# A change to a kernel

A Trainium2 kernel in Tile. Each change is traced through the code before it is run; then its result is given, and at the end why.

## The inputs

From the reference program:

~~~python
D_MODEL = 1024
BATCH = 1
SEQ = 1024
DEPTH = 1
HEAD_DIM = 64
FOX_HEADS = 8
NSA_HEADS = 8
NSA_KV_GROUPS = 2
NSA_REP = NSA_HEADS // NSA_KV_GROUPS
CMP_BLOCK = 32
CMP_STRIDE = 16
CMP_HIDDEN = 256
SLC_BLOCK = 64
SLC_TOPK = 16
WINDOW = 512
Q_BLOCK = 128
REL_BUCKETS = 32
REL_MAX_DIST = 128
D_FF = 4 * D_MODEL
RMS_EPS = 1e-6
NEG_INF = -1e30
FORCED_SCORE = 1e4
SCALE = HEAD_DIM ** -0.5
FOX_W = FOX_HEADS * HEAD_DIM
NSA_W = NSA_HEADS * HEAD_DIM
KV_W = NSA_KV_GROUPS * HEAD_DIM
IN_SPLITS = (FOX_W, FOX_W, FOX_W, FOX_HEADS,
             NSA_W, KV_W, KV_W, KV_W, KV_W, KV_W, KV_W, 3 * NSA_HEADS,
             D_MODEL, D_MODEL)
IN_WIDTH = sum(IN_SPLITS)
kernel_name = "hybrid_fox_nsa_gated_block"
_drawn_inputs = setup_inputs
def setup_inputs(seed: int = 0) -> dict:
    key = jax.random.key(seed)
    ks = jax.random.split(key, 20)
    def w(k, shape, fan_in):
        return jax.random.normal(k, shape, jnp.float32) * fan_in ** -0.5
    def gain(k, shape):
        return 1.0 + 0.05 * jax.random.normal(k, shape, jnp.float32)
    nrm = lambda k, shape: jax.random.normal(k, shape, jnp.float32)
    L = DEPTH
    return {
        "x": nrm(ks[0], (BATCH, SEQ, D_MODEL)),
        "rel_bias_table": 0.5 * nrm(ks[1], (REL_BUCKETS, NSA_HEADS)),
        "g_attn": gain(ks[2], (L, D_MODEL)),
        "w_in": w(ks[3], (L, D_MODEL, IN_WIDTH), D_MODEL),
        "b_forget": 3.0 + 0.5 * nrm(ks[4], (L, FOX_HEADS)),
        "cmp_pe_k": 0.5 * nrm(ks[5], (L, CMP_BLOCK, HEAD_DIM)),
        "cmp_w1_k": w(ks[6], (L, CMP_BLOCK * HEAD_DIM, CMP_HIDDEN), CMP_BLOCK * HEAD_DIM),
        "cmp_w2_k": w(ks[7], (L, CMP_HIDDEN, HEAD_DIM), CMP_HIDDEN),
        "cmp_pe_v": 0.5 * nrm(ks[8], (L, CMP_BLOCK, HEAD_DIM)),
        "cmp_w1_v": w(ks[9], (L, CMP_BLOCK * HEAD_DIM, CMP_HIDDEN), CMP_BLOCK * HEAD_DIM),
        "cmp_w2_v": w(ks[10], (L, CMP_HIDDEN, HEAD_DIM), CMP_HIDDEN),
        "w_br_fox": w(ks[11], (L, FOX_W, D_MODEL), FOX_W),
        "w_br_nsa": w(ks[12], (L, NSA_W, D_MODEL), NSA_W),
        "w_out": w(ks[13], (L, D_MODEL, D_MODEL), D_MODEL),
        "g_mlp": gain(ks[14], (L, D_MODEL)),
        "w_ff1": w(ks[15], (L, D_MODEL, D_FF), D_MODEL),
        "w_ff2": w(ks[16], (L, D_FF, D_MODEL), D_FF),
        "g_final": gain(ks[17], (D_MODEL,)),
    }
def setup_inputs(seed=0):
    import zlib
    import numpy as np
    out = dict(_drawn_inputs(seed))
    spreads = {}
    factors = {'g_attn': 3.498, 'cmp_pe_k': 7.772}
    for name, (base, spread) in spreads.items():
        noise = np.random.default_rng([zlib.crc32(name.encode()), seed]).standard_normal(out[name].shape)
        drawn = base * np.exp(spread * noise) if base else spread * noise
        out[name] = __import__('jax').numpy.asarray(drawn.astype(out[name].dtype))
    for name, factor in factors.items():
        out[name] = (out[name] * factor).astype(out[name].dtype)
    return out
~~~

## The kernel

This version passes the check below. Parts that the changes do not touch are left out, as marked.

~~~python
import math
from contextlib import ExitStack, nullcontext
import numpy as np
import concourse.bass as bass
import concourse.tile as tile
from concourse import mybir
from concourse.masks import make_identity
F32 = mybir.dt.float32
FR = mybir.dt.float32r
BF = mybir.dt.bfloat16
AF = mybir.ActivationFunctionType
OP = mybir.AluOpType
PSUM = bass.MemoryType.PSUM
DRAM = bass.MemoryType.DRAM
P = 128
T = 1024
D = 1024
NT = 8
H = 512
HD = 64
NH = 8
# ... lines 22 to 24 left out
CPAD = 64
# ... lines 26 to 28 left out
HUGE = 3.0e38
O_FQ, O_FK, O_FV, O_FL = 0, 512, 1024, 1536
O_NQ, O_KC, O_VC, O_KS, O_VS, O_KW, O_VW = 1544, 2056, 2184, 2312, 2440, 2568, 2696
O_NG, O_GA, O_GB = 2824, 2848, 3872
# ... lines 33 to 49 left out
class Steps:
    def __init__(self):
        self.steps, self.late, self.ws = [], [], []
    def add(self, cost, fn, w=None):
        if w is not None:
            self.ws.append((len(self.steps), w))
        self.steps.append((cost, fn))
        if cost:
            for e in self.late:
                e[0] -= cost
            while self.late and self.late[0][0] <= 0:
                _, c, f, w = self.late.pop(0)
                self.add(c, f, w)
    def after(self, wait, cost, fn, w=None):
        if self.late:
            wait = max(wait, self.late[-1][0])
        self.late.append([wait, cost, fn, w])
    def wait(self):
        return self.late[-1][0] if self.late else 0
    def flush(self):
        while self.late:
            _, c, f, w = self.late.pop(0)
            self.add(c, f, w)
def interleave(a, b, lead=1.0):
# ... lines 74 to 76 left out
    while i < len(a) or j < len(b):
        if j >= len(b) or (i < len(a) and ca / ta <= cb / tb * lead):
            ca += a[i][0]
            out.append(a[i])
            i += 1
        else:
            cb += b[j][0]
            out.append(b[j])
            j += 1
    return out
def run(steps):
    for _, f in steps:
# ... lines 89 to 94 stand in the diff
        self.w_in = a["w_in"]
        self.wq, self.seq, self.wpos, self.wloaded, self.wdone = [], [], {}, [], []
    def pools(self):
        tc, ctx = self.tc, self.ctx
        self.cp = ctx.enter_context(tc.tile_pool(name="const", bufs=1))
        self.small = ctx.enter_context(tc.tile_pool(name="small", bufs=2))
        self.dp = ctx.enter_context(tc.tile_pool(name="dram", bufs=1, space=DRAM))
        self.ps = ctx.enter_context(tc.tile_pool(name="ps", bufs=1, space=PSUM))
        self.wp = ctx.enter_context(tc.tile_pool(name="wp", bufs=2))
        self.big = ctx.enter_context(tc.tile_pool(name="big", bufs=4))
        self.accs = self.ps.tile([P, H], F32, tag="A", bufs=1, name="accs")
        self.an = 0
    def psS(self, name):
        return self.ps.tile([P, H], F32, tag="S", bufs=3, name=name)
    def psT(self, name):
# ... lines 110 to 113 left out
    def psP(self, name):
        return self.ps.tile([P, H], F32, tag="Pj", bufs=2, name=name)
    def mm(self, *a, **k):
        self.last = self.nc.tensor.matmul(*a, **k)
    def tr(self, *a, **k):
        self.last = self.nc.tensor.transpose(*a, **k)
    def wadd(self, parts, name, shape=(8, P), pool=None, gates=False, now=False):
        self.wq.append((parts, name, shape, pool, gates))
        if now:
            self.place(len(self.wq) - 1)
        return len(self.wq) - 1
    def place(self, w):
        if w not in self.wpos:
            self.wpos[w] = len(self.seq)
            self.seq.append(w)
    def commit(self, st):
        st.flush()
        for _, w in sorted(st.ws):
# ... lines 132 to 138 stand in the diff
            for sl, src in parts:
                self.nc.sync.dma_start(raw if sl is None else raw[:, :, sl], src)
            self.wloaded.append(raw)
    def wsplit(self, n):
        nc = self.nc
        while len(self.wdone) <= min(n, len(self.seq) - 1, self.wcap):
            m = len(self.wdone)
            _, name, shape, pool, gates = self.wq[self.seq[m]]
            raw = self.wloaded[m]
            if gates:
                st = self.wgate
                nc.scalar.copy(st[:, :, 0:32], raw)
                nc.vector.tensor_sub(st[:, :, 32:64], raw, st[:, :, 0:32].bitcast(F32))
                self.wdone.append((st, None))
                continue
            p, t, b = (pool() if callable(pool) else pool) or (self.wp, "w", self.SPL)
            th, tl = (t, t) if callable(pool) else (t + "h", t + "l")
            hi = p.tile([P, *shape], FR, tag=th, bufs=b, name=f"wh_{name}")
            lo = p.tile([P, *shape], FR, tag=tl, bufs=b, name=f"wl_{name}")
            nc.scalar.copy(hi, raw)
            nc.vector.tensor_sub(lo, raw, hi.bitcast(F32))
            self.wdone.append((hi, lo))
    RAW, SPL = 2, 3
    split = []
# ... lines 163 to 168 stand in the diff
        n = self.wpos[w]
        self.wload(n + 1)
        self.wsplit(n)
        self.wload(n + self.RAW)
        if ahead:
            if self.wq[w][1] in self.LATE and len(self.wdone) == n + 1:
                with self.tc.issue_after(self.split[1][0]), self.tc.issue_after(self.split[1][1]):
                    self.wsplit(n + 1)
            self.wsplit(n + 1)
            self.wload(n + 1 + self.RAW)
        return self.wdone[n]
    def wcols(self, c0, n=P):
        return self.w_in[:, c0:c0 + n].rearrange("(k p) c -> p k c", p=P)
# ... lines 182 to 187 left out
    def consts(self):
        nc, cp, a, tmp = self.nc, self.cp, self.a, self.att
        m = self.cmask = cp.tile([P, P], F32, name="cmask")
        nc.gpsimd.memset(m, 0.0)
        nc.gpsimd.affine_select(out=m, in_=m, compare_op=OP.is_ge, fill=BIG, base=0,
# ... lines 193 to 195 left out
        nc.gpsimd.affine_select(out=self.rv, in_=self.rv, compare_op=OP.is_ge, fill=0.0, base=-31,
                                pattern=[[0, 1]], channel_multiplier=1)
        rows = tmp.tile([32, P], F32, tag="ot", bufs=3, name="rows")
        nc.sync.dma_start(rows[0:16], a["cmp_pe_k"].rearrange("l (t s) d -> (l t) (s d)", s=2))
        nc.sync.dma_start(rows[16:32], a["cmp_pe_v"].rearrange("l (t s) d -> (l t) (s d)", s=2))
        pt = self.psA("rowsT")
        self.tr(pt[:, 0:32], rows, self.idn[:32, :32])
# ... lines 203 to 206 left out
    def rstd(self, xt, junk, name):
# ... lines 208 to 211 left out
        nc.scalar.activation(s, ss, AF.Sqrt, scale=1.0 / D, bias=self.eps)
        v = sp.tile([P, 1], F32, tag="v", name="v_" + name)
        nc.vector.tensor_scalar(v, ss, 1.0 / D, EPS, op0=OP.mult, op1=OP.add)
        return self.newton(s, v, name)
    def newton(self, s, v, name):
# ... lines 217 to 220 left out
        nc.vector.scalar_tensor_tensor(t, y, v, y, OP.mult, OP.mult)
        nc.vector.tensor_scalar(t, t, -0.5, 1.5, op0=OP.mult, op1=OP.add)
# ... lines 223 to 225 left out
    def big_tile(self, name, dtype=FR):
        return self.big.tile([P, 8, H], dtype, tag="big", name=name)
    def norm(self, x, y, g, junk, name):
        r = self.rstd(x, junk, name)
        for c in range(2):
            cs = slice(c * H, c * H + H)
            self.normed = self.nc.vector.scalar_tensor_tensor(y[c], x[:, cs], r, g[c], OP.mult, OP.mult).ins
    def turn_tile(self, y, half, j, name, psf=None):
        nc = self.nc
        hi, lo = self.hT[half]
# ... lines 236 to 244 left out
    def proj(self, st, n, half, name, done, psf=None, parts=1):
# ... lines 246 to 248 left out
        def part(q, i):
            hi, lo = self.wget(n, name not in self.LATE or half > 0 or i >= 4)
# ... lines 251 to 253 left out
            hh, hl = self.hT[half]
            ops = ((hi, hh), (hi, hl), (lo, hh)) if parts > 1 else ((lo, hh), (hi, hl), (hi, hh))
            mm = [(w, h, k) for w, h in ops for k in range(8)]
# ... lines 257 to 265 left out
    def proj_half(self, st, n, half, name, done, psf=None):
# ... lines 267 to 270 left out
    def phase_a(self, qs):
        nc, tc, x, fp = self.nc, self.tc, self.a["x"], self.att
        self.hT = [(self.big_tile(f"hTh{h}"), self.big_tile(f"hTl{h}")) for h in range(2)]
# ... lines 274 to 278 left out
        wz = fp.tile([P, H], BF, tag="vt", bufs=self.VT, name="wz")
        nc.vector.memset(wz, 0.0)
        xts = []
        def load(i):
            if i % 2 == 0:
                self.xt = fp.tile([P, 2, T], F32, tag="K", bufs=4, name=f"x_{i // 2}")
            nc.sync.dma_start(self.xt[:, i % 2], x[i * P:(i + 1) * P, :])
            xts.append(self.xt[:, i % 2])
        wps = self.psP("wps")
        for _ in range(self.WARM):
# ... lines 289 to 295 left out
        self.wgate = self.wp.tile([P, 8, P], FR, tag="wh", bufs=self.SPL, name="wh_g")
# ... lines 297 to 306 left out
        def split(steps, at):
            tot, c, k, out = sum(c for c, _ in steps), 0.0, 0, [[]]
            for e in steps:
                if k < len(at) and c >= at[k] * tot:
                    k += 1
                    out.append([])
                out[-1].append(e)
                c += e[0]
            return out
# ... lines 316 to 429 left out
        for half in range(2):
# ... lines 431 to 440 left out
        tb, oh, far = tmp[0:32, 0:NH], tmp[0:32, 8:138], tmp[0:32, 256:384]
# ... lines 442 to 450 left out
        u = fp.tile([8, 2048], F32, tag="V", bufs=2, name="u")
# ... lines 452 to 471 left out
    def q_pair(self, st, c0, name, out, bufs, psf=None):
        nc = self.nc
        n = self.wadd([(None, self.wcols(c0))], name)
        def done(half, ps):
            if half == 0:
                out["q"] = [self.att.tile([P, T], FR, tag="Q", bufs=bufs, name=f"Q{name}_{j}") for j in range(2)]
            c = slice(half * H, half * H + H)
            for j, q in enumerate(out["q"]):
                own = slice(64 * j, 64 * j + 64)
                oth = slice(64 - 64 * j, 128 - 64 * j)
                nc.scalar.activation(q[own, c], ps[own], AF.Copy, scale=-SCALE)
                nc.vector.scalar_tensor_tensor(q[oth, c], ps[own], -SCALE, q[own, c].bitcast(F32),
                                               OP.mult, OP.subtract)
        for half in range(2):
            self.proj_half(st, n, half, name, lambda ps, half=half: done(half, ps), psf)
    def k_pair(self, st, parts, name, alloc, late=None):
# ... lines 488 to 490 left out
        def done(half, ps):
            if half == 0:
                box["k"] = alloc()
            c = slice(half * H, half * H + H)
            for j, (kk, ll) in enumerate(box["k"]):
                own = slice(64 * j, 64 * j + 64)
                oth = slice(64 - 64 * j, 128 - 64 * j)
                nc.scalar.copy(kk[own, c], ps[own])
                nc.scalar.copy(kk[oth, c], ps[own])
                nc.vector.tensor_sub(ll[own, c], ps[own], kk[own, c].bitcast(F32))
                nc.gpsimd.tensor_scalar(ll[oth, c], ll[own, c].bitcast(F32), 1.0, 1.0, op0=OP.mult, op1=OP.mult)
        for half in range(2):
# ... lines 503 to 509 left out
    def v_pair(self, st, parts, name, out, bufs, psf=None, pool=None):
# ... lines 511 to 513 left out
        def done(half, ps):
            if half == 0:
                out["v"] = self.att.tile([P, NT, 2, P], FR, tag="V", bufs=bufs, name=f"V{name}")
            vt = self.att.tile([P, H], F32, tag="vt", bufs=self.VT, name=f"vt{name}{half}")
            nc.scalar.copy(vt, ps)
            box[half] = vt
# ... lines 520 to 528 left out
        for half in range(2):
# ... lines 530 to 534 left out
    def compress(self, st, c0, w1, w2, pecol, name, last):
# ... lines 536 to 540 left out
        def done(half, ps):
            if half == 0:
                box["eb"] = self.att.tile([P, 2, T], F32, tag="K", bufs=4, name=f"e_{name}")
                box["e"] = box["eb"][:, 0].rearrange("p (g m) -> p g m", g=2)
            pv = ps.rearrange("p (m s) -> p m s", s=2)
            for g in range(2):
                for s in range(2):
                    nc.scalar.copy(box["e"][64 * s:64 * s + 64, g, half * 256:half * 256 + 256],
                                   pv[64 * g:64 * g + 64, :, s])
# ... lines 550 to 592 left out
        for half in range(2):
            self.proj_half(st, n, half, name, lambda ps, half=half: done(half, ps))
        s1 = st[-1]
        s1.after(0, 0, lambda: blocks(0))
        for r in range(4):
            s1.after(s1.wait() + self.CW[0], 12 * 110, lambda r=r: mats(r), ns[r])
        s1.after(s1.wait() + self.CW[1], 2 * TR, turn)
        s1.after(s1.wait() + self.CW[1], 8 * 60, lambda: last(*box["hw"]))
# ... lines 601 to 635 left out
        def done(half, ps):
            s = self.att.tile([P, H], F32, tag="vt", bufs=self.VT, name=f"sg{c0}_{f}{half}")
            nc.scalar.activation(s, ps, AF.Tanh, scale=0.5)
            nc.gpsimd.tensor_scalar(s, s, 0.5, 0.5, op0=OP.mult, op1=OP.add)
            nc.sync.dma_start(dst[f * P:(f + 1) * P, half * H:(half + 1) * H], s)
        for half in range(2):
# ... lines 642 to 680 left out
        for x, (p, nm, _) in enumerate(rows):
# ... lines 682 to 684 left out
        for x, (p, _, gate) in enumerate(rows):
            self.scaled = nc.gpsimd.tensor_scalar(p, p, r[:, x:x + 1], 1.0 if gate is None else gate,
                                                  op0=OP.mult, op1=OP.mult).ins
    def turn(self, blocks, dst, name, fold=False):
# ... lines 689 to 702 left out
        src = pt[:, 0:n]
        if len(th.shape) == 3:
            src = src.rearrange("p (a b) -> p a b", b=th.shape[2])
        two = nc.scalar.copy(th, src).ins, nc.vector.tensor_sub(tl, src, th.bitcast(F32)).ins
        self.split = self.split + [two] * (len(self.split) < 2)
# ... lines 708 to 716 left out
        rows = slice(64 * js[0], 64 * js[-1] + 64)
# ... lines 718 to 720 left out
        on, c = self.on[q0 // H], slice(q0 % H, q0 % H + 256)
# ... lines 722 to 729 left out
        return self.att.tile([P, T], F32, tag="P1", bufs=2, name=name)
    def pv(self, chunks, acc_name, done, whole=False):
# ... lines 732 to 755 left out
        steps = []
# ... lines 757 to 772 left out
        rows, s1 = {}, []
# ... lines 774 to 802 left out
        blk = lambda x, t: rows[x][:, t * P:(t + 1) * P]
# ... lines 804 to 816 left out
        dst = self.of_d[h * HD:(h + 1) * HD, :]
        s2 = self.pv(chunks, f"f{h}_{g}", lambda acc: self.finish(acc, (j,), dst, g * 256, f"f{h}_{g}"))
        return s1, s2
    def nsa_unit(self, p, g, qf, ksf, kwf, vf):
        nc = self.nc
        g_ = p // 2
        rows, s1 = {}, []
# ... lines 824 to 838 left out
        def row(kind, j, x, w, tag, nm):
            if (kind, j, x) not in rows:
                rows[kind, j, x] = self.att.tile([P, w], F32, tag=tag, bufs=2, name=nm)
            return rows[kind, j, x]
        s1.append((0, load_bias))
        for j in range(2):
            h = 2 * p + j
            for x, i in enumerate((a, b)):
# ... lines 847 to 857 left out
                near = 0 if n <= H else min(e - CPAD for _, e in self.pieces(CPAD + n) if e - CPAD >= n - H)
                spans = [(0, CPAD, "c", lambda i=i, j=j: rows["wc"][:, j, 56 - 8 * i:56 - 8 * i + CPAD], dc)]
                if near:
                    spans.append((CPAD, CPAD + near, "s",
                                  lambda near=near, h=h: self.farb[:, h:h + 1].to_broadcast([P, near]), dp))
# ... lines 863 to 881 left out
        of = lambda x: (lambda acc: acc.rearrange("p (j x q) -> p j x q", j=2, x=2)[:, :, x])
        two = lambda t: t.rearrange("p (j q) -> p j q", j=2)
# ... lines 884 to 901 left out
        dst = None if (p, g) in self.KEEP else self.on_d[p * P:(p + 1) * P, :]
        s2 = self.pv(chunks, f"n{p}_{g}", lambda acc: self.finish(acc, (0, 1), dst, g * 256, f"n{p}_{g}"), True)
        return s1, s2
    KEEP = (3, 1), (3, 2)
    gorder = (3, 0, 2, 1)
    norder = (0, 3, 1, 2)
    def order(self, p):
        return self.norder
    LAT = 2000.0
    def attend(self, units, feed, holds=(), calls={}):
        cum = [0.0]
        for c, _ in feed:
# ... lines 914 to 923 left out
        def rate():
            done, lo, hi = cum[self.fed], 0.0, 1e9
            for t, kind, c in bounds:
                slope = (c - done) / max(t - self.att_ns, 500.0)
                if kind == 0 and c > done:
                    if slope > hi:
                        return hi
                    lo = max(lo, slope)
                elif kind == 1 and c >= done and t > self.att_ns:
                    if slope < lo:
                        return lo
                    hi = min(hi, slope)
# ... lines 936 to 953 left out
        def emit(steps):
            for e in steps:
# ... lines 956 to 961 left out
                if c:
                    trail.append((self.att_ns, self.last.ins))
                    self.ends = self.ends[-11:] + [self.last.ins]
                self.owed += c * rate()
                while free() and self.owed >= 0.5 * (cum[self.fed + 1] - cum[self.fed]):
                    one()
        prev, mark = [], 0.0
        for self.unit, (s1, s2, k) in enumerate(units + [([], [], len(feed))]):
            while self.fed < k:
# ... lines 971 to 973 left out
            while prev and free() and self.att_ns + cum[self.fed] - mark < (self.LAT if self.unit > 1 else self.LAT1):
                one()
            both = interleave(s1, prev, self.LEAD)
            at = max([i for i, x in enumerate(both) if any(x is y for y in s1)], default=-1) + 1
# ... lines 978 to 988 left out
    def attention(self):
# ... lines 990 to 994 left out
        def fox_qkv(st, p):
            out = {}
            def alloc():
                kt = [self.att.tile([P, 2, T], FR, tag="K", bufs=4, name=f"Kf{p}_{j}") for j in range(2)]
                out["k"] = [(x[:, 0], x[:, 1]) for x in kt]
                return out["k"]
            psf = self.psS if len(st) == 4 else None
            self.k_pair(st, [(None, self.wcols(O_FK + p * P))], f"fk{p}", alloc)
            self.q_pair(st, O_FQ + p * P, f"fq{p}", out, 4, psf)
            self.v_pair(st, [(None, self.wcols(O_FV + p * P))], f"fv{p}", out, 2, psf,
                        (lambda: (self.att, "PT", self.PTB)) if psf else None)
            return out
        qs4, f1 = [Steps() for _ in range(4)], Steps()
        self.early = {n: lambda: (self.att, "Q", 4) for n in ("fq0", "fv0")}
        self.gates(qs4)
        pairs = [fox_qkv(qs4, 0)]
        for st in qs4:
            self.commit(st)
        gl = [(O_GA, f, self.ga_d) for f in range(8)] + [(O_GB, f, self.gb_d) for f in range(8)]
        dl, holds = [0], []
        for p in range(1, 4):
            holds.append((len(f1.steps), 8 * (p - 1)))
            pairs.append(fox_qkv((f1,), p))
            f1.flush()
            dl.append(len(f1.steps))
# ... lines 1020 to 1026 stand in the diff
            out = kvs[g]
            def alloc():
                kst = self.att.tile([P, 2, CPAD + T], FR, tag="KS", bufs=1, name=f"ks{g}")
                kwt = self.att.tile([P, 2, T], FR, tag="KW", bufs=1, name=f"kw{g}")
                for x in range(2):
                    nc.gpsimd.tensor_scalar(kst[:, x, 0:CPAD], self.kcmp[:, g, x, :].bitcast(F32), 1.0, 1.0,
                                            op0=OP.mult, op1=OP.mult)
                out["ks"] = (kst[:, 0], kst[:, 1])
                out["kw"] = (kwt[:, 0], kwt[:, 1])
                return [(kst[:, 0, CPAD:], kst[:, 1, CPAD:]), out["kw"]]
            self.k_pair((st,), two(g, O_KS, O_KW), f"nk{g}", alloc, late)
        def nsa_v(st, g):
            self.v_pair((st,), two(g, O_VS, O_VW), f"nv{g}", kvs[g], 2)
        def nsa_q(st, p):
            out = {}
# ... lines 1042 to 1050 stand in the diff
        while len(gl) > self.NGATE:
            self.branch_gate((f2,), *gl.pop(0))
        nsa_v(f2, 1)
        nsa_q(f2, 2)
        f2.flush()
        late = []
        holds2.append((len(f2.steps), 7))
        nsa_k(f2, 1, late)
        f2.flush()
        for g in self.norder:
            due.append(late[g > 1])
        holds2.append((late[0] - 1, 8))
        nsa_q(f2, 3)
        f2.flush()
        due += [len(f2.steps)] * 4
        while len(gl) > self.HALVES:
            self.branch_gate((f2,), *gl.pop(0))
        fa, fb = Steps(), Steps()
        while gl:
            self.branch_gate((fa, fb), *gl.pop(0))
        f2.flush()
        base = len(f2.steps)
        f2.ws += [(base + i, w) for i, w in fa.ws]
        f2.steps += fa.steps
        f2.add(0, self.load_of)
        base = len(f2.steps)
        f2.ws += [(base + i, w) for i, w in fb.ws]
        f2.steps += fb.steps
        holds2.append((len(f2.steps), 9))
        f2.add(0, lambda: self.load_on(()))
        due[14] = len(f2.steps)
        base = len(f2.steps)
        self.branch_fox(f2)
        for n, at in enumerate(self.ON):
            at += base
            f2.ws = [(i + (i >= at), w) for i, w in f2.ws]
            f2.steps.insert(at, (0, lambda n=n: self.load_on((n,))))
        holds2.append((at, 13))
        self.commit(f2)
        self.commit(f2)
        with tc.tile_pool(name="fox", bufs=2) as fp:
            self.att = fp
            self.phase_a([st.steps for st in qs4])
            with tc.issue_after(self.turned[1]), tc.issue_after(self.last.ins):
                u = self.rel_tables()
            for q, st in enumerate(qs4[2:]):
                if q:
                    with tc.issue_after(self.logs):
                        self.rel_table_y(u)
                for n, (_, f) in enumerate(st.steps):
                    with tc.issue_after(self.last.ins) if n else nullcontext():
                        f()
                self.wcap = 1 << 30
            units = []
            for h in range(NH):
                o, j = pairs[h // 2], h % 2
                for g in self.gorder:
                    units.append((*self.fox_unit(h, g, lambda o=o, j=j: o["q"][j], lambda o=o, j=j: o["k"][j],
                                                 lambda o=o: o["v"]), dl[h // 2]))
# ... lines 1110 to 1118 stand in the diff
                for g in self.order(p):
                    units.append((*self.nsa_unit(p, g, lambda j, o=o: o["q"][j], lambda kv=kv: kv["ks"],
                                                 lambda kv=kv: kv["kw"], lambda kv=kv: kv["v"]), due[len(units)]))
            self.WS, self.WV = 1.0, 1.0
            tail, k = 0.0, len(f2.steps)
            while tail < self.LEAVE:
                k -= 1
# ... lines 1126 to 1133 stand in the diff
    ON3 = 16
    FILL = {(2, 0): -9, (2, 1): -7, (3, 0): -5, (3, 1): -4}
    FST = 6
    def load_o(self, tiles, src, js, name):
        nc = self.nc
        for j in js:
            for half, t in enumerate(tiles):
                c = slice(0, H)
                if name == "on" and j == 3:
                    c = (slice(0, 256), slice(256, H))[half]
                raw = self.att.tile([P, H], F32, tag="vt", bufs=self.VT, name=f"or{name}{half}{j}")
                nc.sync.dma_start(raw[:, c], src[j * P:(j + 1) * P, half * H + c.start:half * H + c.stop])
                nc.scalar.copy(t[:, j, c], raw[:, c])
                nc.gpsimd.tensor_sub(t[:, 4 + j, c], raw[:, c], t[:, j, c].bitcast(F32))
# ... lines 1148 to 1151 left out
    def branch(self, st, wa, stage, name, of, done, wide=False):
        nc = self.nc
        ns = [self.wadd([(None, wa[:, f2 * 256:f2 * 256 + 256].rearrange("(k p) c -> p k c", p=P))],
                        f"br{name}{f2}", shape=(4, 256)) for f2 in range(4)]
        order = [(f, half) for f in range(8) for half in range(2)]
        if wide:
            order = [(f, half) for fs in (range(6), range(6, 8)) for half in (0, 1) for f in fs]
        for x, (f, half) in enumerate(order):
            n, fx, box = ns[f // 2], f % 2, {}
            def part(i, f=f, fx=fx, half=half, n=n, box=box, x=x):
                at = self.FILL.get((x, i), -1)
                with (self.tc.issue_after(self.ends[at]) if wide and x > 1 else nullcontext()):
                    part_(i, f, fx, half, n, box, x)
            def part_(i, f, fx, half, n, box, x):
                hi, lo = self.wget(n)
                if i == 0:
                    box["sg"] = stage(f, half)
                    psf = self.psS if wide and x % 5 > 1 else self.psP
                    box["ps"] = psf(f"br{name}{f}{half}")
                o = of()[half]
                mm = [(w, k + d) for ks in ((0, 1, 2), (3,)) for w, d in ((lo, 0), (hi, 4), (hi, 0))
                      for k in ks]
                for m in range(6 * i, 6 * i + 6):
                    w, k = mm[m]
                    self.mm(box["ps"], w[:, k % 4, fx * P:(fx + 1) * P], o[:, k],
                                     start=m == 0, stop=m == 11)
                if i == 1:
                    done(f, half, box["ps"], box["sg"])
            for i in range(2):
                st.add(6 * MM, lambda i=i, part=part: part(i), n)
    def branch_fox(self, st):
        nc = self.nc
        def done(f, half, ps, sg):
            nc.vector.tensor_mul(sg, ps, sg)
            nc.sync.dma_start(self.ga_d[f * P:(f + 1) * P, half * H:(half + 1) * H], sg)
# ... lines 1187 to 1189 left out
                sg = self.att.tile([P, H], F32, tag="vt", bufs=self.VT, name=f"msf{f}{half}")
# ... lines 1191 to 1198 left out
        self.of = [self.big_tile(f"of{half}") for half in range(2)]
        self.load_o(self.of, self.of_d, range(4), "of")
    def merge(self):
# ... lines 1202 to 1206 left out
        xp = self.o4 = self.ctx.enter_context(tc.tile_pool(name="o4", bufs=8))
# ... lines 1208 to 1210 left out
        def done(f, half, ps, sg):
            sg, pf = sg
            nc.vector.tensor_mul(sg, ps, sg)
            nc.vector.tensor_add(sg, sg, pf)
            if mrg[half] is None:
                mrg[half] = (hx_tile(f"mh{half}") if half else self.big_tile("mh0"), hx_tile(f"ml{half}"))
            th, tl = (t[:, f] for t in mrg[half])
            nc.scalar.copy(th, sg)
            nc.vector.tensor_sub(tl, sg, th.bitcast(F32))
# ... lines 1220 to 1244 left out
        def wpart(acc, xx, w, k0, t, first, last):
            hi, lo = self.wget(w)
# ... lines 1247 to 1251 left out
        def x1_done(i, ch, acc):
# ... lines 1253 to 1256 left out
            if ch == 1:
                nc.sync.dma_start(self.x1_d[i * P:(i + 1) * P, :], x)
                junk = dest("t1" if th else "b11", j, self.big_tile, whole=True)
                r = self.rstd(x.rearrange("p (a b) -> p a b", b=P), junk, f"m{i}")
                for c in range(2):
                    cs = slice(c * H, c * H + H)
                    nc.vector.scalar_tensor_tensor(x[:, cs], x[:, cs], r, gm[:, cs], OP.mult, OP.mult)
                ys[i] = [x[:, 0:H], x[:, H:D]]
        def wout(r):
# ... lines 1266 to 1268 left out
            def part(n, i):
                u, ch = blocks[n]
                mine = [x for x in range(8) if blocks[x][1] == ch]
                first, last = n == mine[0], n == mine[-1]
# ... lines 1273 to 1287 left out
        V = self.hv = {}
# ... lines 1289 to 1293 left out
        def dest(key, j, alloc, whole=False):
# ... lines 1295 to 1298 left out
        def split(key, j, src, alloc):
            hi, lo = dest(key, j, alloc)
            nc.scalar.copy(hi, src)
            self.tlast = nc.vector.tensor_sub(lo, src, hi.bitcast(F32)).ins
        def first_half(j, c):
            pv = turned(ys[j], c, f"m{j}")
            hi, lo = dest("b21" if c else "b11", j, self.big_tile)
# ... lines 1306 to 1312 left out
        def second_half(j, c):
            pv = turned(ys[4 + j], c, f"m{4 + j}")
            t1 = q(odd[:, j % 2])
            if c == 0:
                nc.vector.tensor_sub(t1, pv, bf[j][:, 0:4, :])
                split("t1", j, t1, self.big_tile)
                return
            two = xp.tile([P, 2, H], F32, tag="o", name=f"bt_{j}")
            b22, t2 = q(two[:, 0]), q(two[:, 1])
            nc.scalar.copy(b22, pv)
            nc.vector.tensor_sub(t2, b22, t1)
            split("t2", j, t2, self.big_tile)
            nc.vector.tensor_sub(t1, t2, bf[j][:, 0:4, :])
            split("t3", j, t1, hx_tile)
            nc.vector.tensor_sub(t2, bf[j][:, 4:8, :], t2)
            rest.append(lambda: (split("b22", j, b22, hx_tile), split("t4", j, t2, hx_tile)))
        rest = []
        def placed(at, extra, steps):
            for n, (c, f) in sorted([*zip(at, extra), *enumerate(steps)], key=lambda x: x[0]):
                if c:
                    with tc.issue_after(self.last.ins), tc.high_priority(offset=0 if n == int(n) else self.TP):
# ... lines 1334 to 1338 left out
        run(wout(0))
        self.wload(self.wpos[wo[1, *self.WO[1][-1]]])
# ... lines 1341 to 1353 left out
        done, self.defer = self.defer, None
        for u in range(self.LEADU):
            done[u, 0]()
        for u in range(self.LEADU):
            done[u, 1]()
            rest[u]()
    WOT = (0, 1, 4, 5), (2, 3), (6, 7)
    WO = ([(u, ch) for ch in range(2) for u in range(4)],
          [(3, 1), (2, 1), (3, 0), (2, 0), (1, 1), (1, 0), (0, 0), (0, 1)],
          [(0, 1), (0, 0), (1, 0), (1, 1), (2, 0), (2, 1), (3, 0), (3, 1)])
    AT1 = (6.1, 7.1, 8.1, 9.1, 10.1, 11.1)
    AT2 = (1.1, 3.1, 8.1, 9.1, 11.1, 12.1, 11.2, 13.2)
    AT3 = (12.1, 13.1, 14.1, 15.1, 13.2)
# ... lines 1367 to 1372 stand in the diff
    GROUP_OF = (0, 0, 1, 1, 2, 2, 3)
    def ff1_prepare(self):
        self.hid_d = self.dp.tile([self.NU, 7, P, H], F32, name="hid_d")
        self.raw1, self.wop, self.uns = {}, {}, {}
    def raw_half(self, u, x):
        if (u, x) not in self.raw1:
            if (u, x) == (1, 1):
                t = self.o4.tile([P, 8, P], F32, tag="p", bufs=2, name="w1_11")
            else:
# ... lines 1382 to 1386 left out
    def wsplit1(self, u, g):
# ... lines 1388 to 1392 left out
        if g == 0:
            src = self.raw_half(u, 0)
        elif g == 3:
            src = self.raw_half(u, 1)[:, 4:8]
        else:
            src = self.wsum(u)[g - 1]
        hi = self.wp.tile([P, n, P], FR, tag="wh", bufs=self.SPL, name=f"w1h{u}{g}")
        lo = self.wp.tile([P, n, P], FR, tag="wl", bufs=self.SPL, name=f"w1l{u}{g}")
        nc.scalar.copy(hi, src)
        nc.vector.tensor_sub(lo, src, hi.bitcast(F32))
        self.wop[u, g] = {k: (hi[:, 4 * i:4 * i + 4], lo[:, 4 * i:4 * i + 4]) for i, k in enumerate(keys)}
    def wsum(self, u):
        if u not in self.uns or "sums" not in self.uns[u]:
            e = self.nc.gpsimd if u > 1 else self.nc.vector
            a, b = self.raw_half(u, 0), self.raw_half(u, 1)
            p, q = (self.wp.tile([P, 8, P], F32, tag="wr", bufs=self.RAW, name=f"ss{x}_{u}") for x in range(2))
            with self.tc.issue_after(self.tlast) if u == 1 else nullcontext():
# ... lines 1410 to 1413 left out
            self.uns.setdefault(u, {})["sums"] = p, q
        return self.uns[u]["sums"]
    def ff1(self, u, i):
        wk, hk, bank = self.FIRST[i]
        U = self.uns.setdefault(u, {})
        def part(x):
            self.wsplit1(u, self.GROUP_OF[i])
            wh, wl = self.wop[u, self.GROUP_OF[i]][wk]
            h = self.hv[hk]
            fresh = x == 0 and i in (0, 1, 3)
            if fresh:
                alloc = {(2, 1): self.psX, (3, 0): self.psT, (3, 1): self.psT}
                U[bank] = alloc.get((u, i), self.psS if bank == "X" else self.psP)(f"f{bank}{u}{i}")
            w, hh = ((wl, h[:, 0:4]), (wh, h[:, 4:8]), (wh, h[:, 0:4]))[x]
            last = x == 2 and i in (1, 5, 6)
            for k in range(4):
                self.mm(U[bank], w[:, k, :], hh[:, k, :], start=fresh and k == 0, stop=last and k == 3,
                        skip_group_check=True)
# ... lines 1432 to 1440 left out
    def ff1_done(self, u, i):
        nc, fp, U = self.nc, self.o4, self.uns[u]
        def hq(n):
            both = ("h11", "h21"), ("h22", "s1"), ("s2", "s4"), ("s3", "h12")
            x, y = next(x for x in both if n in x)
            for v, w in both if u == self.NU - 1 else ((x, y),):
                if v + w not in U:
                    U[v + w] = fp.tile([P, 2, H], F32, tag="o", name=f"{v}{w}_{u}")
            U[n] = U[x + y][:, int(n == y)]
            return U[n]
        def out(n):
            nc.sync.dma_start(self.hid_d[u, self.HOPS.index(n)], U[n])
        def act(c, src=None):
            nc.scalar.activation(c, c if src is None else src, AF.Relu)
            nc.scalar.activation(c, c, AF.Square)
        def add(n, bank):
# ... lines 1457 to 1475 left out
            add_to("s1", nc.vector.tensor_add, "h21", "h22")
# ... lines 1477 to 1481 left out
            add_to("s4", nc.vector.tensor_sub, "h12", "s2")
    def hidden(self):
        order = [(u, i) for u in range(self.LEADU) for i in range(2, 7)]
        order += [(u, i) for u in range(self.LEADU, self.NU) for i in range(7)]
        need = [(u, self.GROUP_OF[i]) for u, i in order]
        gs = [g for n, g in enumerate(need) if n == 0 or need[n - 1] != g]
# ... lines 1488 to 1496 left out
    SECOND = (("h11", "w11", "X", (0, 0)), ("s1", "t1", "Z", (1, 1)), ("s2", "t2", "X", (0, 1)),
              ("s3", "t3", "X", (1, 1)), ("h22", "t4", "X", (1, 0)), ("s4", "w22", "Z", (0, 1)),
              ("h12", "w21", "W", (0, 0)))
    G = 4
    def output(self):
        nc, a, G = self.nc, self.a, self.G
# ... lines 1503 to 1505 left out
        W, ops, banks, box = {}, {}, {}, {"n": 0}
        def quadrant(c, k):
            x, y = int(k[1]) - 1, int(k[2]) - 1
            src = a["w_ff2"][c * G * 256:(c + 1) * G * 256, y * H:(y + 1) * H]
            return src.rearrange("(u x p) c -> x p u c", x=2, p=P)[x]
        def load(c, k):
            if c < nch and (c, k) not in W:
                W[c, k] = []
                for q in range(G // 2):
                    tag, b = ("p", 2) if k == "w12" else ("o", 8)
                    t = self.o4.tile([P, 2, H], F32, tag=tag, bufs=b, name=f"{k}_{c}{q}")
                    nc.sync.dma_start(t, quadrant(c, k)[:, 2 * q:2 * q + 2])
                    W[c, k].append(t)
# ... lines 1519 to 1534 left out
        def operand(name, parts):
# ... lines 1536 to 1538 left out
            for q in range(G // 2):
                s = slice(2 * q, 2 * q + 2)
                src = parts(q)
# ... lines 1542 to 1544 left out
        def prep(n):
# ... lines 1546 to 1548 left out
            hk, wk = self.SECOND[i][:2]
# ... lines 1550 to 1553 left out
            if n == 0:
                src = quadrant(c, wk)
# ... lines 1556 to 1560 left out
        two = [self.psT, self.psT, self.psP, self.psP]
# ... lines 1562 to 1629 left out
            x = self.wp.tile([P, D], F32, tag=tag, bufs=self.RAW if tag == "wr" else self.SPL, name=f"x2_{i}")
# ... lines 1631 to 1696 left out
~~~

## The check

Each version is built for the chip and then run in the instruction-level simulator with its race detector on. The run must end, and the outputs must be finite and agree with the reference within bounds. A version can fail by a data race, a semaphore race, a deadlock, NaN or inf, wrong values, a read of memory that it has not written, or a refusal by the build. The simulator fills memory that was never written with NaN and refuses most reads of bytes that still belong to an earlier tile. Tile gives a tile its slot at its first write; tiles of one tag take their slots in the order in which the code first writes them, while other ready work may be reordered; a deadlock over slots is found when the kernel is built.

## Change 1, to the kernel above

~~~diff
--- before.py
+++ after.py
@@ -89,6 +89,11 @@
         f()
 MM = 216.0
 TR = 108.0
+class Homes:
+    def __init__(self, near, far, tags):
+        self.near, self.far, self.tags = near, far, tags
+    def tile(self, shape, dtype, tag, **k):
+        return (self.near if tag in self.tags else self.far).tile(shape, dtype, tag=tag, **k)
 class Kernel:
     def __init__(self, ctx, tc, a, out):
         self.ctx, self.tc, self.nc, self.a, self.out = ctx, tc, tc.nc, a, out
@@ -132,7 +137,7 @@
             self.place(w)
         return st.steps
     def wload(self, n):
-        while len(self.wloaded) <= min(n, len(self.seq) - 1):
+        while len(self.wloaded) <= min(n, len(self.seq) - 1, self.lcap):
             parts, name, shape, _, gates = self.wq[self.seq[len(self.wloaded)]]
             p, t, b = self.early.get(name, lambda: (self.wp, "wr", self.RAW))()
             raw = p.tile([P, 8, 32] if gates else [P, *shape], F32, tag=t, bufs=b, name=f"wr_{name}")
@@ -163,6 +168,7 @@
     LATE = ("fq1",)
     early = {}
     wcap = 3
+    lcap = 1 << 30
     VT, VTN = 2, 3
     PTB = 4
     def wget(self, w, ahead=True):
@@ -1020,7 +1026,8 @@
         holds.append((len(f1.steps), 24))
         self.compress_kv((f1,), lambda: self.branch_gate((f1,), *gl.pop(0)))
         self.commit(f1)
-        f0, f2, kvs, qs = Steps(), Steps(), [{}, {}], []
+        gu = [(gl.pop(0), gl.pop(0)) for _ in range(self.GU)]
+        f0, f0q, f2, kvs, qs = Steps(), Steps(), Steps(), [{}, {}], []
         two = lambda g, c0, c1: [(slice(0, HD), self.wcols(c0 + g * HD, HD)),
                                  (slice(HD, P), self.wcols(c1 + g * HD, HD))]
         def nsa_k(st, g, late=None):
@@ -1042,9 +1049,11 @@
             self.q_pair((st,), O_NQ + p * P, f"nq{p}", out, 4, None if p else self.psS)
             qs.append(out)
         nsa_k(f0, 0)
-        nsa_q(f0, 0)
         nsa_v(f0, 0)
         self.commit(f0)
+        lcap = len(self.seq) - 1
+        nsa_q(f0q, 0)
+        self.commit(f0q)
         nsa_q(f2, 1)
         f2.flush()
         due, holds2 = [0] * 4 + [len(f2.steps)] * 4, []
@@ -1110,9 +1119,16 @@
             self.DM = {k: 6000.0 for k in dl[2:3]}
             self.attend(units, f1.steps, holds)
             self.DM = {}
-        with tc.tile_pool(name="nsa", bufs=2) as np_:
+        with tc.tile_pool(name="nsa", bufs=2) as np_, ExitStack() as ctx_pool:
             self.att, self.VT, self.PTB = np_, self.VTN, 3
-            run(f0.steps)
+            self.lcap = self.wcap = lcap
+            with tc.tile_pool(name="sums", bufs=1) as sp_:
+                run(f0.steps)
+                self.h_sums(sp_)
+                self.gate_pairs(gu, sp_)
+            far = ctx_pool.enter_context(tc.tile_pool(name="rows", bufs=2))
+            self.att = Homes(np_, far, ("KS", "KW", "Q", "V", "vt"))
+            run(f0q.steps)
             units = []
             for p in range(NH // 2):
                 o, kv = qs[p], kvs[p // 2]
@@ -1126,8 +1142,9 @@
                 tail += f2.steps[k][0]
             self.attend(units, f2.steps[:k], holds2, {self.ON3: lambda: self.load_on((3,))})
             run(f2.steps[k:])
+    GU = 6
     NGATE = 7
-    HALVES = 3
+    HALVES = 2
     CW = 3000, 2000
     LEAVE = 7000.0
     ON = 9, 17, 25
@@ -1367,6 +1384,133 @@
     TP = 0
     LEADU = 4
     NU = NFF // 2
+    PAIR_OF = (0, 0, 1, 2, 3, 1, 3)
+    def h_sums(self, pool):
+        nc = self.nc
+        V, GP = nc.vector, nc.gpsimd
+        (h0, l0), (h1, l1) = self.hT
+        blk = lambda t, n: t[:, 4 * n:4 * n + 4]
+        B = {"b11": (blk(h0, 0), blk(l0, 0)), "b21": (blk(h0, 1), blk(l0, 1)),
+             "b12": (blk(h1, 0), blk(l1, 0)), "b22": (blk(h1, 1), blk(l1, 1))}
+        for k in ("t1", "t2", "t3", "t4"):
+            B[k] = tuple(pool.tile([P, 4, H], FR, tag=k + x, name=f"h{k}{x}") for x in "hl")
+        self.hb = B
+        f = lambda k, x, s: B[k][x][:, s].bitcast(F32)
+        cs = [slice(2 * c, 2 * c + 2) for c in range(2)]
+        def split(k, s):
+            nc.scalar.copy(B[k][0][:, s], f(k, 1, s))
+            V.tensor_sub(B[k][1][:, s], f(k, 1, s), f(k, 0, s))
+        for s in cs:
+            t1, t2, t3, t4 = (f(k, 1, s) for k in ("t1", "t2", "t3", "t4"))
+            GP.tensor_sub(t3, f("b22", 0, s), f("b12", 0, s))
+            GP.tensor_add(t3, t3, f("b22", 1, s))
+            GP.tensor_sub(t3, t3, f("b12", 1, s))
+            V.tensor_sub(t1, f("b12", 0, s), f("b11", 0, s))
+            V.tensor_add(t1, t1, f("b12", 1, s))
+            V.tensor_sub(t1, t1, f("b11", 1, s))
+            V.tensor_sub(t2, f("b22", 0, s), t1)
+            V.tensor_add(t2, t2, f("b22", 1, s))
+            V.tensor_sub(t4, f("b21", 0, s), t2)
+            split("t2", s)
+        for s in cs:
+            split("t1", s)
+        for s in cs:
+            GP.tensor_add(f("t4", 1, s), f("t4", 1, s), f("b21", 1, s))
+            split("t3", s)
+        for s in cs:
+            split("t4", s)
+    def gate_pairs(self, units, pool):
+        nc, V = self.nc, self.nc.vector
+        raws, ops, U = {}, {}, [{} for _ in units]
+        def load(u):
+            if u >= len(units) or u in raws:
+                return
+            raws[u] = []
+            for x, (c0, f, _) in enumerate(units[u]):
+                p, tag, b = (self.att, "Q", 4) if u % 2 else (self.wp, "wr", self.RAW)
+                t = p.tile([P, 8, P], F32, tag=tag, bufs=b, name=f"gp{u}{x}")
+                nc.sync.dma_start(t, self.wcols(c0 + f * P))
+                raws[u].append(t)
+        def split(u, g):
+            if (u, g) in ops:
+                return
+            if g:
+                split(u, 0)
+            a, b = raws[u]
+            if g and "s1" not in U[u]:
+                s = U[u]["s1"] = pool.tile([P, 4, P], F32, tag="s1", name=f"gs{u}")
+                V.tensor_add(s, b[:, 0:4], b[:, 4:8])
+                V.tensor_sub(b[:, 0:4], a[:, 0:4], b[:, 0:4])
+                V.tensor_sub(a[:, 0:4], s, a[:, 0:4])
+                V.tensor_sub(a[:, 4:8], a[:, 4:8], a[:, 0:4])
+            src = (a, a, U[u].get("s1"), b)[g]
+            n = 4 if g == 2 else 8
+            hi = self.wp.tile([P, n, P], FR, tag="wh", bufs=self.SPL, name=f"gph{u}{g}")
+            lo = self.wp.tile([P, n, P], FR, tag="wl", bufs=self.SPL, name=f"gpl{u}{g}")
+            nc.scalar.copy(hi, src)
+            V.tensor_sub(lo, src, hi.bitcast(F32))
+            ops[u, g] = hi, lo
+        def out(t, u, x, half):
+            _, f, dst = units[u][x]
+            nc.gpsimd.tensor_scalar(t, t, 0.5, 0.5, op0=OP.mult, op1=OP.add)
+            nc.sync.dma_start(dst[f * P:(f + 1) * P, half * H:(half + 1) * H], t)
+        def tanh(t, src):
+            nc.scalar.activation(t, src, AF.Tanh, scale=0.5)
+        def done(u, i):
+            G = U[u]
+            if i in (0, 6):
+                t = G["c", i] = self.att.tile([P, H], F32, tag="vt", bufs=self.VT, name=f"gv{u}{i}")
+            if i == 2:
+                G["two"] = self.att.tile([P, 2, H], F32, tag="V", bufs=2, name=f"gw{u}")
+            if i == 0:
+                nc.scalar.copy(t, G["X"])
+            elif i == 1:
+                t = G["c", 0]
+                V.tensor_add(t, G["W"], t)
+                tanh(t, t)
+                out(t, u, 0, 0)
+            elif i in (2, 3):
+                nc.scalar.copy(G["two"][:, i - 2], G["XZ"[i - 2]])
+            elif i in (4, 5):
+                t = G["two"][:, 5 - i]
+                V.tensor_add(t, G["XZ"[i - 4]], t)
+                tanh(t, t)
+                out(t, u, 5 - i, 1)
+            else:
+                tanh(t, G["X"])
+                out(t, u, 1, 0)
+        order = [(u, i) for u in range(2) for i in range(2)] + [(u, i) for u in range(2) for i in range(2, 7)]
+        order += [(u, i) for u in range(2, len(units)) for i in range(7)]
+        need = [(u, self.PAIR_OF[i]) for u, i in order]
+        gs = [g for n, g in enumerate(need) if n == 0 or need[n - 1] != g]
+        load(0)
+        load(1)
+        k = -1
+        for n, (u, i) in enumerate(order):
+            if n == 0 or need[n] != need[n - 1]:
+                k += 1
+            for v, g in gs[k:k + 3]:
+                load(v)
+                split(v, g)
+            if i == 5:
+                load(u + 2)
+                if u == len(units) - 1:
+                    self.lcap = self.wcap = 1 << 30
+                    self.wload(len(self.wloaded) + 1)
+            wk, hk, bank = self.FIRST[i]
+            g = self.PAIR_OF[i]
+            c = 4 * (wk in ("a12", "s4", "a22"))
+            wh, wl = (t[:, c:c + 4] for t in ops[u, g])
+            hh, hl = self.hb[hk]
+            fresh = i in (0, 1, 3)
+            if fresh:
+                U[u][bank] = {"X": self.psS, "W": self.psP, "Z": self.psT}[bank](f"g{bank}{u}")
+            for x, (w, h) in enumerate(((wl, hh), (wh, hl), (wh, hh))):
+                with self.tc.issue_after(self.last.ins):
+                    for j in range(4):
+                        self.mm(U[u][bank], w[:, j, :], h[:, j, :], start=fresh and x + j == 0,
+                                stop=x == 2 and i in (1, 5, 6) and j == 3, skip_group_check=True)
+            done(u, i)
     FIRST = (("a11", "b11", "X"), ("a12", "b21", "W"), ("s2", "t2", "X"), ("s1", "t1", "Z"),
              ("s3", "t3", "X"), ("s4", "b22", "Z"), ("a22", "t4", "X"))
     GROUPS = (("a11", "a12"), ("s2", "s1"), ("s3", "s4"), ("a22",))
~~~

### Trace

1. The hunks in order.
 - `Homes`: sends each tag to pool `near` or `far`.
 - `wload`: its bound gains `self.lcap`, a class value of `1 << 30`.
 - `attention`: `gu` pops 12 gates as 6 pairs. `f0` now holds `nsa_k`, `nsa_v`; `f0q` holds `nsa_q(…, 0)`; local `lcap = len(self.seq) - 1` is taken between their commits.
 - NSA phase: sets `self.lcap = self.wcap = lcap`, opens pool `sums`, runs `f0`, `h_sums`, `gate_pairs`; then opens `rows`, installs `Homes`, runs `f0q`.
 - Constants: `GU = 6`, `HALVES` 3 to 2.
 - `h_sums`: eight `[P, 4, H]` tiles, read from `hT`.
 - `gate_pairs`: tags `wr` (2 slots), `wh`/`wl` (3), `Q` (4), `V` (2), `vt` (3), `s1` (1), and PSUM tiles through `psS`, `psP`, `psT`.

2. Algebra of the activations. `t1 = b12 - b11`, `t2 = b22 - t1`, `t3 = b22 - b12`, `t4 = b21 - t2`, each adding the low parts. `t2` is taken from `t1` before `split("t1", s)`, and `t4` from `t2` before `split("t2", s)`. In `GP.tensor_add(f("t4", 1, s), …)` the bytes were written by `V.tensor_sub(t4, …)` in the first loop. All GpSimd operands are in SBUF. This is right.

3. Algebra of the weights. Gate 0 is `a`, gate 1 is `b`. `s = a21 + a22`; `b[:, 0:4] = a11 - a21` (s3); `a[:, 0:4] = s - a11` (s2); `a[:, 4:8] = a12 - s2` (s4). Does this overwrite a11 before its operand exists? `if g: split(u, 0)` comes first. Groups by index are 0: (a11, a12), 1: (s2, s4), 2: (s1), 3: (s3, a22), which agrees with `PAIR_OF = (0, 0, 1, 2, 3, 1, 3)` and the offset `c`.

4. Outputs.
 - i=0 saves P1; i=1 gives W+P1 = c11.
 - i=2 saves X=U2; i=3 saves Z=P5.
 - i=4 gives X+P5 for gate 1, half 1; `two[:, 5 - 4]` is P5, correct.
 - i=5 gives Z+U2 for gate 0, half 1, correct.
 - i=6 gives X for gate 1, half 0; the sign of `t4` makes the addition right.
 
 Bank X is read between accumulating groups. The Trainium skill's PSUM page allows a synchronised read of a partial sum, and only i=0 starts X, so no second start clears its bits.

5. Slots of `wh`, three. `gs` begins (0,0), (1,0), (0,1), (0,2), (0,3), (0,1), (0,3), (1,1). At k=0 the first three are made. At k=1, (0,2) takes (0,0)'s slot, whose matmuls n=0,1 are emitted. At k=2, (0,3) takes (1,0)'s. At k=5 (i=5), (1,1) is needed while (0,1) is still to be read; (0,2) was last read at i=3, and slots come from a free pool, so it is free. At k=6, (1,2) takes (0,1)'s. In the middle, at the second (2,1), (3,0) takes (2,2)'s. At the end nothing new follows (5,3). No circular wait here by itself.

6. Slots of `wr`, two. `load(0)` takes two `wr` tiles: `u % 2` is 0, so `p, tag, b` is `(self.wp, "wr", self.RAW)` for x = 0 and x = 1. Are both slots free when `gate_pairs` starts? That depends on what `wload` has loaded already, so the tail of `f1` has to be run by hand.

7. Call the last weight of `f1` index N. `seq` is fixed by the commits before anything runs: `f0` follows `f1`, then `f0q`, then `f2`. `nsa_k(f0, 0)` and `nsa_v(f0, 0)` each pass one `parts` list. The `wadd` lines of `k_pair` and `v_pair` are left out, but the list form is what `wadd(parts, …)` takes, and the `raw[:, :, sl]` loop puts both 64-column parts into one raw tile. That makes nk0 = N+1, nv0 = N+2, `lcap` = N+2, and nq0 = N+3.

8. `wget(N)` runs while `lcap` is still `1 << 30`, because `self.lcap = …` is assigned only after the fox pool. With RAW = 2:
 - `self.wload(n + 1)` loads up to N+1.
 - `self.wsplit(n)` splits N.
 - `self.wload(n + self.RAW)` loads up to N+2.
 - with `ahead`, `self.wsplit(n + 1)` splits N+1 (nk0), freeing a slot.
 - `self.wload(n + 1 + self.RAW)` loads up to N+3, which is nq0.
 
 The loop `while len(self.wloaded) <= min(n, …)` includes its bound, so N+3 is loaded and `len(self.wloaded)` = N+4. The two `wr` slots hold nv0 and nq0 when the NSA phase begins.

9. Could the last `f1` use call with `ahead` false? `proj` gives false only for names in `LATE = ("fq1",)`. If N is a compression matrix, its call is in lines left out; the default is `ahead=True`. That is the remaining doubt beside step 7.

10. `run(f0.steps)` under the new caps. `wget(N+1)`: `wload` does nothing since N+4 > N+2; `wsplit(N+2)` splits nv0 and frees its raw. `wget(N+2)`: `wsplit(N+3)` is bounded by `self.wcap` = N+2, so nq0 is not split. The raw of nq0 keeps one `wr` slot, with its two readers still to come in `wsplit`.

11. `gate_pairs` now needs two slots. gp00 takes the one that nv0 left. gp01 must wait until nq0's raw is released. Its readers are `nc.scalar.copy(hi, raw)` and the `tensor_sub` in `wsplit`, first called for it in `run(f0q.steps)`, after all pairs. Could the scheduler move that split forward? It writes `wh_nq0` with tag `wh`, which is first written after every `gph…` tile in code order. `gph01` needs `s`, from `V.tensor_add(s, b[:, 0:4], b[:, 4:8])`, and `b` is gp01. So gp01 waits on nq0's split, that split's slot order waits on gph01, and gph01 waits on gp01: a closed cycle, found at build.

12. Does the release inside the loop help? `self.lcap = self.wcap = 1 << 30` at i=5 of the last pair is followed by `self.wload(len(self.wloaded) + 1)`, which only loads two more raws; it splits nothing and comes after gp01. It presumes both `wr` slots empty.

13. Other places.
 - `Q`: pairs 1 and 3 fill four slots; pair 5 reuses pair 1's, whose readers are emitted.
 - `V`: nv0 holds one slot, and each `gw` ends with its two stores.
 - `gl`: the pops inside `compress_kv` are left out; 16 less 12 leaves at most 4, and the `while` loops cope.
 - Space: `sums` is 8 × 8192 + 2048 = 67584 bytes per partition, closed before `rows` opens; the full total cannot be formed from the printed lines.

14. Weighing. The arithmetic and `wh` rotation hold. The one fault is the `wr` slot kept by nq0's raw, prefetched in `f1` before the cap exists. If the unseen lines give one weight per pair and look ahead as elsewhere, it occurs on every schedule and is met at build. The forecast is a deadlock over slots, with doubt left by the omitted lines.

Verdict before the run: it deadlocks (chance of passing: 27 in 100).

### Result

The version deadlocked.

~~~text
DeadlockException: Deadlock detected!
Tile gp01_4310 (needed by I-4311, InstDMACopy from kernel.py::1432) is waiting for a slot of tag 'wr' of pool 'wp' (bufs=2); all of that tag's slots are held by gp00_4308, wr_nq0_4037.
Tile gp50_4816 (needed by I-4817, InstDMACopy from kernel.py::1432) is waiting for a slot of tag 'Q' of pool 'nsa' (bufs=4); all of that tag's slots are held by gp10_4312, gp11_4314, gp30_4550, gp31_4552.
Tile ks1_7193 (needed by I-7195, InstTensorScalarPtr from kernel.py::1039) is waiting for a slot of tag 'KS' of pool 'nsa' (bufs=1); all of that tag's slots are held by ks0_4150.
If the tiles on a line above must be live at the same time, raise bufs= for their tag or give some of them another tag.
  line 1837, in kernel: with tile.TileContext(nc, schedule_with_timeline_sim=True) as tc:
~~~

## Trying a fix

Steps 8 to 11 found this fault. The message's `wr_nq0_4037` is the raw that step 8 prefetched; with `gp00_4308` it fills the 2 `wr` slots that `gp01_4310` needs. The cap must hold before `wget` looks ahead in `f1`, so it belongs where `lcap` is computed.

~~~diff
--- before.py
+++ after.py
@@ -1052,5 +1052,5 @@
         nsa_v(f0, 0)
         self.commit(f0)
-        lcap = len(self.seq) - 1
+        lcap = self.lcap = len(self.seq) - 1
         nsa_q(f0q, 0)
         self.commit(f0q)
~~~

The look-ahead of `f1` now stops at nv0, whose raw is released inside `f0`, so gp00 and gp01 find both `wr` slots. Pair 5 uses `Q`, so the release at i=5 finds `wr` readable for nq0 and its successor. The `Q` and `KS` lines should go with the first, because their holders' readers are already emitted. The SBUF total, the slots behind `psT` and accuracy remain open; passing is more likely than not. Chance of passing: 76 in 100.

The patched version was refused by the build.

~~~text
DOES NOT COMPILE: [INTERNAL_ERROR] [NCC_INLA001] Unhandled exception with message: === BIR verification failed ===
Reason: Instruction output is consumed by FP32r matmult I-4407 but is not rounded to FP32r
Instruction: I-4276
Opcode: TensorTensor
Instruction Source: (TensorTensor: I-4276)Source Kernel "kernel:"File "kernel.py",line 1411
Output index: 0
Argument AP:
Access Pattern: [[2048,128],[1,1024]]
Offset: 0
Memory Location: {ht2l_4265}@SB<0,185248>(128x8192)#Internal DebugInfo: <ht2l_4265||[128, 4, 512]>
[cut]
~~~

### A second try, on top of the first

The run shows the deadlock gone; a build fault that it hid now shows. The first try fell short of nothing in its own cause. The message, cut after its first fault, says that I-4276, a `TensorTensor`, writes `ht2l_4265` unrounded while FP32r matmul I-4407 consumes that tile. Its output covers 1024 elements of each 2048-element row: `V.tensor_sub(t2, f("b22", 0, s), t1)`, where `t2` is the low tile bitcast to F32. The later rounded write in `split` does not excuse it. `h_sums` does the same with `t1`, `t3` and `t4`, including GpSimd's writes. A repair must keep the running sums in F32 tiles that no matmul reads. `sums` has little visible room, whereas tag `Q` has 4 slots of 4096 bytes, unused until `gate_pairs`: exactly four `[P, 2, H]` halves.

~~~diff
--- before.py
+++ after.py
@@ -1398,9 +1398,10 @@
         f = lambda k, x, s: B[k][x][:, s].bitcast(F32)
         cs = [slice(2 * c, 2 * c + 2) for c in range(2)]
-        def split(k, s):
-            nc.scalar.copy(B[k][0][:, s], f(k, 1, s))
-            V.tensor_sub(B[k][1][:, s], f(k, 1, s), f(k, 0, s))
-        for s in cs:
-            t1, t2, t3, t4 = (f(k, 1, s) for k in ("t1", "t2", "t3", "t4"))
+        def split(k, s, t):
+            nc.scalar.copy(B[k][0][:, s], t)
+            V.tensor_sub(B[k][1][:, s], t, f(k, 0, s))
+        for n, s in enumerate(cs):
+            t1, t2, t3, t4 = (self.att.tile([P, 2, H], F32, tag="Q", bufs=4, name=f"hs{k}{n}")
+                              for k in range(1, 5))
             GP.tensor_sub(t3, f("b22", 0, s), f("b12", 0, s))
             GP.tensor_add(t3, t3, f("b22", 1, s))
@@ -1412,12 +1413,9 @@
             V.tensor_add(t2, t2, f("b22", 1, s))
             V.tensor_sub(t4, f("b21", 0, s), t2)
-            split("t2", s)
-        for s in cs:
-            split("t1", s)
-        for s in cs:
-            GP.tensor_add(f("t4", 1, s), f("t4", 1, s), f("b21", 1, s))
-            split("t3", s)
-        for s in cs:
-            split("t4", s)
+            split("t2", s, t2)
+            split("t1", s, t1)
+            GP.tensor_add(t4, t4, f("b21", 1, s))
+            split("t3", s, t3)
+            split("t4", s, t4)
     def gate_pairs(self, units, pool):
         nc, V = self.nc, self.nc.vector
~~~

Every write to the eight `sums` tiles now has dtype FR, and the arithmetic is the same. Each half's four `Q` tiles have all their readers in code before the next half or `gp10` asks for a slot, so no slot cycle arises, and a 4096-byte tile does not enlarge the tag. The cut message may hide another refusal, and accuracy against the bounds has not been seen yet. These doubts are smaller than the case for passing. Chance of passing: 80 in 100.

The patched version passed the check.

The patched version passed, so both faults are gone in the check; it was not run on a chip. The patch cures both: the cap holds during `f1`, and the sums stand in F32 tiles. It gives up the split order across the halves, and the second half and `gp10` now wait for `Q` slots. The room in `sums` was not measured. No run tested a `t1`, `t3` or `t4` write alone.

## Why change 1 failed

The deciding rule is the stated slot order: tiles of one tag are first written in code order, so a split whose `wh` tile comes after the pairs' tiles cannot free a slot that the pairs need. Before the change, no foreign `wr` tile stood between the load of nq0's raw and its split.

The second rule is the build's and comes from its message: where an FP32r matmul consumes a tile, the build refuses a `TensorTensor` that writes that tile unrounded, here even though `split` overwrote the bytes with rounded values before the matmul. The kernel before the change kept such running values, for instance `t1` and `t2` of `second_half`, in tiles that its printed matmuls do not read.

On a chip. The build stops while the instructions are being ordered, so no program exists and nothing reaches a chip.

The trace in hindsight. The forecast of a deadlock was right, and steps 8, 10 and 11 decided it.

Recounted: N+3 against `lcap` = N+2, eight tiles of 8192 bytes plus 2048 giving 67584, and the `gs` order all hold.

Steps 7 and 9 rested on left-out lines; that nq0 was loaded early is now settled by the first message. Step 14's "The one fault" is too narrow: step 2 checked the algebra of `h_sums` but not the dtype of its writes, and the build refused one of those, the write of `t2`, once the deadlock was gone; its message is cut after that one. Step 13 left the space total open; the pass settles that the patched version fits.

To carry over. When a change inserts tiles of a shared tag between a prefetching loader and the step that consumes its last raw, check that this raw cannot hold a slot that those tiles need. Where a prefetch cap is to prevent that, it must be set before the previous phase's look-ahead runs, not at the start of the new phase. Check too that no tile read by an FP32r matmul serves as F32 scratch.
